# A change to a kernel

A Trainium2 kernel in raw Bass. Each change is traced through the code before it is run; then its result is given, and at the end why.

## The inputs

From the reference program:

~~~python
D_MODEL = 2048
BATCH = 1
SEQ = 512
DEPTH = 1
MEM_LEN = 256
A_HEADS = 6
A_HEAD_DIM = 128
A_KV_RANK = 256
IDX_HEADS = 16
IDX_DIM = 64
TOPK_MAX = 256
Q_BLOCK = 128
B_HEADS = 12
B_KV_HEADS = 2
B_HEAD_DIM = 64
WINDOW = 128
BAND_BLOCK = 128
C_HEADS = 4
C_HEAD_DIM = 128
NUM_BUCKETS = 32
MAX_DISTANCE = 128
EPS = 1e-6
A_WIDTH = A_HEADS * A_HEAD_DIM
B_WIDTH = B_HEADS * B_HEAD_DIM
B_KV_WIDTH = B_KV_HEADS * B_HEAD_DIM
C_WIDTH = C_HEADS * C_HEAD_DIM
N_BRANCH = 3
IN_SIZES = (A_WIDTH, A_KV_RANK, IDX_HEADS * IDX_DIM, IDX_DIM, IDX_HEADS, A_WIDTH,
            B_WIDTH, B_KV_WIDTH, B_KV_WIDTH, B_WIDTH,
            C_WIDTH, C_WIDTH,
            N_BRANCH * D_MODEL)
IN_COLS = sum(IN_SIZES)
HEAD_DIM = 64
MIX_WIDTH = D_MODEL
N_HEADS_A = (MIX_WIDTH // 2) // HEAD_DIM
N_HEADS_B = (MIX_WIDTH // 2) // HEAD_DIM
WIDTH_A = N_HEADS_A * HEAD_DIM
WIDTH_B = N_HEADS_B * HEAD_DIM
IN_WIDTH = 4 * WIDTH_A + 4 * WIDTH_B
T5_MAX_DISTANCE = 1024
GRID_W = 64
NA_ROWS = 8
def setup_inputs(seed=0):
    out = dict(first_inputs(seed))
    for name, value in second_inputs(seed + 1).items():
        if name != "x":
            out[name + "_2"] = value
    return out
def setup_inputs(seed=0):
    import zlib
    import numpy as np
    out = dict(_drawn_inputs(seed))
    spreads = {}
    factors = {'norm_g': 4.299,
     'kv_norm_g': 8.0,
     'idx_k_ln_g': 7.492,
     'idx_k_ln_b': 8.0,
     'q_norm_a': 8.0,
     'k_norm_a': 8.0,
     'q_norm_b': 8.0,
     'k_norm_b': 8.0,
     'sinks_b': 27.52,
     'mem_norm_g': 8.0,
     'q_norm_c': 8.0,
     'k_norm_c': 8.0,
     'gate_bias': 8.0,
     't5_bias_2': 7.757,
     'na_rpb_2': 6.154,
     'ln_bias_2': 2.842}
    for name, (base, spread) in spreads.items():
        noise = np.random.default_rng([zlib.crc32(name.encode()), seed]).standard_normal(out[name].shape)
        drawn = base * np.exp(spread * noise) if base else spread * noise
        out[name] = __import__('jax').numpy.asarray(drawn.astype(out[name].dtype))
    for name, factor in factors.items():
        out[name] = (out[name] * factor).astype(out[name].dtype)
    return out
~~~

## The kernel

This version passes the check below. Parts that the changes do not touch are left out, as marked.

~~~python
from contextlib import ExitStack
import numpy as np
import concourse.bass as bass
from concourse import mybir
F32 = mybir.dt.float32
F32R = mybir.dt.float32r
ACT = mybir.ActivationFunctionType
ALU = mybir.AluOpType
AX = mybir.AxisListType
P = 128
D, T, MEM = 2048, 512, 256
KT = D // P
# ... lines 13 to 28 left out
G_UP, G_WO, G_IN2, G_OUT2 = 52, 60, 68, 100
# ... lines 30 to 94 left out
def build_kernel(nc, wst, xt_in, mem_in, par_in, con_in, pos_in, tab1_in, tab2_in, rpb_in, lng_in, lnb_in, out):
# ... lines 96 to 113 left out
    with ctx:
# ... lines 115 to 322 left out
        def split_hi(act, c, s, early=False):
            act.wait_ge(w_loaded[s], 8 * (c - s) - 16)
            act.wait_ge(chunk_used, c - 3 if early else c - 1)
            act.activation(w_hi[s][:], w_raw[s][:], ACT.Copy).then_inc(hi_ready, 1)
        def split_lo(dve, c, s):
            dve.wait_ge(hi_ready, c + 1)
            dve.tensor_tensor(w_lo[s][:], w_raw[s][:], w_hi[s][:].bitcast(F32), ALU.subtract).then_inc(lo_ready, 1)
# ... lines 330 to 380 left out
        PARTS_1 = ((0, 3), (3, 6), (6, 10), (10, 14), (14, 15), (15, 16))
        PARTS_2 = ((0, 4), (4, 8), (14, 15), (8, 10), (10, 14), (15, 16))
# ... lines 383 to 416 left out
        def _(sp):
# ... lines 418 to 458 left out
            with sp.Fori(G_IQ, G_OUT2 + 1) as g:
# ... lines 460 to 465 left out
            def load_y(n):
                k0, k1 = PARTS_2[Y_LOADS[n]]
                sp.dma_start(o_raw[:, k0:k1, :], y_d[k0:k1].rearrange("n p t -> p n t")).then_inc(y_loaded[n], 16)
            sp.wait_ge(chunk_used, 2 * G_OUT2 - 1)
# ... lines 470 to 473 left out
            last_weights(2 * G_OUT2 + 2)
            sp.wait_ge(chunk_used, 2 * G_OUT2)
# ... lines 476 to 479 left out
            for c in range(2 * G_OUT2 + 3, 2 * N_GROUPS):
# ... lines 481 to 494 left out
        def _(pe):
# ... lines 496 to 797 left out
            def up_group(j, first=False):
                for s in range(2):
                    chunk_ready(pe, 2 * j + (2 * G_UP + s))
                    for kt in range(CK):
                        k = CK * s + kt
                        if first:
                            parts_split(pe, k, PARTS_1, 0)
# ... lines 805 to 930 left out
            def y_split(pe, k):
                for n, (k0, k1) in enumerate(PARTS_2):
                    if k == k0:
                        pe.wait_ge(oh_s, len(PARTS_1) + n + 1)
                        pe.wait_ge(olo_s, len(PARTS_1) + n + 1)
# ... lines 936 to 947 left out
            def early_products(c, kts):
                if 0 in kts:
                    chunk_ready(pe, 2 * G_OUT2 + c)
# ... lines 951 to 967 left out
            def out_group(n_out, s):
# ... lines 969 to 979 left out
                for c in range(4):
# ... lines 981 to 990 left out
                    if not early:
                        chunk_ready(pe, 2 * G_OUT2 + 4 * n_out + c)
# ... lines 993 to 997 left out
            for b in range(TB):
# ... lines 999 to 1004 left out
                for c in range(4):
                    if b == 0:
                        chunk_ready(pe, 2 * G_OUT2 + 12 + c)
# ... lines 1008 to 1015 left out
        def _(act):
# ... lines 1017 to 1079 left out
            split_hi(act, 8, 0, early=True)
            act.wait_ge(rs_s, 3)
            act.activation(ssk[:, 8:16], ssk[:, 0:8], ACT.Sqrt).then_inc(rt_s, 1)
            split_hi(act, 9, 1, early=True)
# ... lines 1084 to 1087 left out
            for c in (9, 10, 11):
                if c > 9:
                    split_hi(act, c, c % 2)
                for i in range(4 * (c - 8), 4 * (c - 8) + 4):
                    tr_hi(i)
            split_hi(act, 12, 0)
            act.wait_ge(w_loaded[1], 16 * 5)
            copy(ik_hi_w[:], w_raw[1][:]).then_inc(hi_ready, 1)
            def hi2(g):
                split_hi(act, 2 * g + 1, 1)
                split_hi(act, 2 * g + 2, 0)
# ... lines 1099 to 1111 left out
            split_hi(act, 14, 0)
# ... lines 1113 to 1128 left out
            split_hi(act, 2 * G_IQ, 0)
            kv_out(1)
            split_hi(act, 2 * G_IQ + 1, 1)
# ... lines 1132 to 1137 left out
            split_hi(act, 2 * G_IQ + 2, 0)
            root(4, 24)
            split_hi(act, 2 * G_IQ + 3, 1)
            iq_out(G_IQ, 0)
            split_hi(act, 2 * G_IQ + 4, 0)
            root(5, 8)
            split_hi(act, 2 * G_IQ + 5, 1)
            iq_out(G_IQ + 1, 1)
            split_hi(act, 2 * G_IQ + 6, 0)
            split_hi(act, 2 * G_IQ + 7, 1)
            iq_out(G_IQ + 2, 0)
            split_hi(act, 2 * G_IQ + 8, 0)
# ... lines 1150 to 1182 left out
            def idx_act(i, last=False):
                for par in range(2):
                    g, t = 2 * i + (G_MIX + par), 2 * i + par
                    for e in range(2):
# ... lines 1187 to 1192 left out
                        split_hi(act, 2 * g + (1 + e), 1 - e)
# ... lines 1194 to 1234 left out
            def mix_item(kind, it0, i, par, last=False):
                it = 2 * i + (it0 + par)
                g = 2 * i + (G_MIX + 6 + it0 + par)
                for hs in range(4):
                    if hs == 0:
                        split_hi(act, 2 * g + 1, 1)
                    att_act(kind, it, hs, params[:, bass.ds(4 * i + (PAR["sink"][0] + 2 * par), 2)] if kind == "B" else None, last)
                    if hs == 2:
                        split_hi(act, 2 * g + 2, 0)
                if last:
                    act.wait_ge(o_ready, 18)
                    for p in range(2):
                        part_hi(PARTS_1, p, 1)
                mix_out(g, i, par, 6 + it0)
            for kind, it0, n in (("B", 2, ITEMS_B), ("C", 8, ITEMS_C), ("A", 12, ITEMS_A)):
                with act.Fori(0, n // 2 - (kind == "A")) as i:
                    for par in range(2):
                        mix_item(kind, it0, i, par)
            for par in range(2):
                mix_item("A", 12, ITEMS_A // 2 - 1, par, last=(par == 1))
            for p in range(2, 4):
                part_hi(PARTS_1, p, 1)
            split_hi(act, 2 * G_UP + 1, 1)
            for p in range(4, 6):
                part_hi(PARTS_1, p, 1)
            def up_hi_out(j):
                act.wait_ge(up_ch, 5 * j + 5)
                copy(act_a[0][:, bass.ds(2 * j, 2), :], m_acc[:], scale=0.5).then_inc(up_hi, 1)
            split_hi(act, 2 * G_UP + 2, 0)
            up_hi_out(0)
            with act.Fori(1, 8) as j:
                hi2(j + G_UP)
                up_hi_out(j)
            with act.Fori(0, 4) as i:
                for s in range(2):
                    g = 2 * i + (G_WO + s)
                    hi2(g)
                    act.wait_ge(x1f_s, 4 * i + (2 * s + 6))
                    copy(act_b[0][:, bass.ds(4 * i + 2 * s, 2), :], stage[s][:]).then_inc(x1h_s, 1)
            def exp2(kind, step, cc):
                u, w = unit_of(step, cc), 512 if kind == "A2" else 256
                slot, off = at2(kind, cc)
                for e in range(2):
                    pr = prob[:, 2 * slot + e, off:off + w]
                    act.wait_ge(m2_ready, 2 * u + (e + 1))
                    act.activation(pr, pr, ACT.Exp, bias=nmx[:, cc, e:e + 1], accum_out=rs[:, cc, e:e + 1]).then_inc(e2_ready, 1)
            def last_hi(k, par):
                act.wait_ge(o2_ready, k + 1)
                copy(act_b[0][:, k, :], o_st[par][:]).then_inc(oh_s, 1)
            def y_hi(p):
                k0, k1 = PARTS_2[p]
                act.wait_ge(y_loaded[Y_LOADS.index(p)], 32)
                copy(act_b[0][:, k0:k1, :], o_raw[:, k0:k1, :]).then_inc(oh_s, 1)
            def pair_step(step, par, kind, before, new, final=False):
                for cc in range(4):
                    g = 2 * step + (G_IN2 + cc // 2)
                    if kind:
                        split_hi(act, 2 * g + (cc % 2 + 1), 1 - cc % 2)
                        if cc % 2 == 0:
                            for c in (cc, cc + 1):
                                exp2(kind, step, c)
                    if new:
                        if not kind:
                            split_hi(act, 2 * g + (cc % 2 + 1), 1 - cc % 2)
                        if cc == 1:
                            summed(g)
                            dst, src = q_rows(new, qkvg[1 - par][0][:], bank[0][:])
                            copy(dst, src)
                            dst, src = q_rows(new, q_raw[new == "N2"][:], bank[0][:])
                            copy(dst, src).then_inc(ev_act, 1)
                        elif cc == 3:
                            if final:
                                for p in range(2):
                                    y_hi(p)
                            summed(g)
                            if not (isinstance(step, int) and step == 0):
                                act.wait_ge(ev_dve, evac_dve(step - 1, 1))
                            act.activation(th_2[:, par, :], bank[in2_banks(kind, cc)[1]][:], ACT.Tanh, scale=0.5).then_inc(ev_act, 1)
            pair_step(0, 1, None, None, "A2")
            pair_step(1, 0, "A2", None, "A2")
            with act.Fori(0, 3) as i:
                pair_step(2 * i + 2, 1, "A2", "A2", "A2")
                pair_step(2 * i + 3, 0, "A2", "A2", "A2")
            pair_step(8, 1, "A2", "A2", "N2")
            pair_step(9, 0, "M2", "A2", "N2")
            with act.Fori(0, 2) as i:
                pair_step(2 * i + 10, 1, "M2", "M2", "N2")
                pair_step(2 * i + 11, 0, "M2", "M2", "N2")
            pair_step(14, 1, "M2", "M2", "N2")
            pair_step(15, 0, "M2", "M2", "N2", final=True)
            split_hi(act, 2 * G_OUT2 + 1, 1)
            for c in range(4):
                exp2("M2", 16, c)
            last_hi(14, 0)
# ... lines 1329 to 1334 stand in the diff
                act.wait_ge(w_loaded[c % 2], 8 * (2 * G_OUT2 + c - c % 2) - 16)
                act.wait_ge(chunk_used, 2 * G_OUT2 + (12 if c == 15 else 11))
                act.activation(last_hi_w[c - 12][:], w_raw[c % 2][:], ACT.Copy).then_inc(hi_ready, 1)
            def rows_out(n_out):
                for c in range(1 if n_out else 3, 5):
# ... lines 1340 to 1346 stand in the diff
                        last_split_hi(c)
                act.wait_ge(chunk_used, 2 * G_OUT2 + 4 * n_out + 4)
                for b in range(2):
                    last = copy(z[:, b, 512 * n_out:512 * n_out + 512], bank[4 * (n_out % 2) + b][:])
                last.then_inc(ev_act, 1)
            for n_out in range(3):
                rows_out(n_out)
            for b in range(TB):
                act.wait_ge(ln_e, b + 1)
                act.activation(ssk[:, b:b + 1], rsk[:, b:b + 1], ACT.Sqrt).then_inc(rt2_s, 1)
        @block.vector
        def _(dve):
            for first, n in ((l_ready, 8), (m_ready, 8), (p_ready, 8), (pt_dve, 4), (o_ready, 2), (i_acc, 6),
                             (up_ev, 3), (up_lo, 1), (x1f_s, 4), (ev_dve, 4)):
                dve.sem_inc(first, n)
            def scaled(dst, src, by):
                return dve.tensor_scalar(dst, src, by, None, ALU.mult)
            dve.wait_ge(par_s, 16)
            def mem_lo(m, halves=(0, 1)):
                for n in halves:
                    dve.wait_ge(mh_s, 2 * m + n + 1)
                    dve.scalar_tensor_tensor(out=mem_t[1][:, 2 * m + n, :], in0=mem_raw[:, m, n * MEM:(n + 1) * MEM],
                                             scalar=pcol("mem_g", 2 * m + n), in1=mem_t[0][:, 2 * m + n, :].bitcast(F32),
                                             op0=ALU.mult, op1=ALU.subtract).then_inc(ml_s, 1)
            def first_split_lo(c, kt):
                cols = slice(512 * kt, 512 * kt + 512)
                dve.wait_ge(first_hi if kt < 3 else hi_ready, 3 * c + kt + 1 if kt < 3 else c + 1)
                dve.tensor_tensor(lo_m[c][:, cols], raw_m[c][:, cols], hi_m[c][:, cols].bitcast(F32), ALU.subtract)\
                    .then_inc(first_lo if kt < 3 else lo_ready, 1)
            def mem_out(kv):
                dve.wait_ge(chunk_used, 4 * kv + 4)
                dve.wait_ge(rs_s, 2)
                scaled((mem_kn, mem_vn)[kv][:, 0, :], bank[2 * kv][:], rstd[:, 0:1]).then_inc(ev_dve, 1)
            def rows_copied(jobs):
                for n in jobs:
                    _, _, a, b, dst = BIAS_JOBS[n]
                    dve.wait_ge(pb_s, n - n % 2 + 2)
                    dve.tensor_copy(dst, bank[n % 4][0:dst.shape[0], 0:b - a]).then_inc(pe_s, 1)
            def tr_scale(i):
                dve.wait_ge(rbc_s, 1)
                if i >= 2:
                    dve.wait_ge(tt_s, i - 1)
                    dve.wait_ge(tl_s, i - 1)
                dve.scalar_tensor_tensor(out=tr_h[i % 2][:], in0=x_raw[:, i, :], scalar=pcol("norm_g", i),
                                         in1=rbc[:], op0=ALU.mult, op1=ALU.mult).then_inc(th_s, 1)
            def tr_lo(i):
                dve.wait_ge(tt_s, i + 1)
                dve.tensor_tensor(act_a[1][:, i, :], tr_h[i % 2][:], act_a[0][:, i, :].bitcast(F32), ALU.subtract)\
                    .then_inc(tl_s, 1)
            for c in range(4):
                for kt in range(4):
                    mem_lo(2 * c + kt // 2, (kt % 2,))
                    first_split_lo(c, kt)
            def mem_split_lo(c):
                dve.wait_ge(hi_ready, c + 1)
                dve.tensor_tensor(lo_m[c % 4][:], raw_m[c % 4][:], hi_m[c % 4][:].bitcast(F32), ALU.subtract).then_inc(lo_ready, 1)
            mem_split_lo(4)
            mem_split_lo(5)
            dve.wait_ge(sq_used, 4)
            dve.tensor_copy(row_sums[0][:], bank[6][:, 0:256]).then_inc(rows_s, 1)
            mem_split_lo(6)
            dve.wait_ge(stm_s, 1)
            dve.tensor_scalar(ssq[:, 0:4], bank[5][:, 0:4], 1.0 / D, EPS, ALU.mult, ALU.add).then_inc(rs_s, 1)
            mem_split_lo(7)
            dve.wait_ge(rt_s, 1)
            dve.reciprocal(rstd[:, 0:4], ssq[:, 4:8]).then_inc(rs_s, 1)
            mem_out(0)
            dve.wait_ge(sq_used, 12)
            dve.tensor_copy(row_sums[1][:], bank[7][:, 0:256]).then_inc(rows_s, 1)
            dve.wait_ge(stx_s, 1)
            dve.tensor_scalar(ssk[:, 0:8], bank[5][:, 8:16], 1.0 / D, EPS, ALU.mult, ALU.add).then_inc(rs_s, 1)
            dve.wait_ge(rt_s, 2)
            dve.reciprocal(rsk[:, 0:8], ssk[:, 8:16]).then_inc(rs_s, 1)
            dve.wait_ge(rs_s, 4)
            for b in range(TB):
                last = scaled(rdiag[:, b, :], ident, rsk[:, 2 * b:2 * b + 1])
            last.then_inc(rd_s, 1)
            split_lo(dve, 8, 0)
            dve.wait_ge(rb_s, 1)
            dve.tensor_copy(rbc[:], bank[7][:]).then_inc(rbc_s, 1)
            tr_scale(0)
            for i in range(KT):
# ... lines 1429 to 1433 left out
                if i == 1:
                    split_lo(dve, 9, 1)
                if i == 2:
                    mem_out(1)
                if i in (6, 10):
                    split_lo(dve, 9 + i // 4, (9 + i // 4) % 2)
# ... lines 1440 to 1446 left out
            split_lo(dve, 12, 0)
# ... lines 1448 to 1454 left out
            def lo2(g):
                split_lo(dve, 2 * g + 1, 1)
                split_lo(dve, 2 * g + 2, 0)
# ... lines 1458 to 1484 left out
            split_lo(dve, 14, 0)
            dve.wait_ge(sp_h, 1)
            dve.tensor_tensor(ckv_t[1][:], ckv_f[:], ckv_t[0][:].bitcast(F32), ALU.subtract).then_inc(sp_l, 1)
            split_lo(dve, 15, 1)
# ... lines 1489 to 1513 left out
            split_lo(dve, 2 * G_IQ, 0)
            kv_out(1, range(1, TB))
            split_lo(dve, 2 * G_IQ + 1, 1)
# ... lines 1517 to 1543 left out
            split_lo(dve, 2 * G_IQ + 2, 0)
            key_sums(range(TB))
            means(24, P)
            split_lo(dve, 2 * G_IQ + 3, 1)
# ... lines 1548 to 1556 left out
            split_lo(dve, 2 * G_IQ + 4, 0)
# ... lines 1558 to 1564 left out
            split_lo(dve, 2 * G_IQ + 5, 1)
# ... lines 1566 to 1572 left out
            split_lo(dve, 2 * G_IQ + 6, 0)
            keys_out((0, 1))
            split_lo(dve, 2 * G_IQ + 7, 1)
            iq_out(G_IQ + 2, 0)
            split_lo(dve, 2 * G_IQ + 8, 0)
# ... lines 1578 to 1600 left out
            for s in range(2):
                split_lo(dve, 2 * (G_Q + s) + 1, 1)
                if s == 0:
                    mem_keys_out()
                split_lo(dve, 2 * (G_Q + s) + 2, 0)
# ... lines 1606 to 1637 left out
            def idx_dve(i, last=False):
                for par in range(2):
                    g, t = 2 * i + (G_MIX + par), 2 * i + par
                    for e in range(2):
# ... lines 1642 to 1649 left out
                        split_lo(dve, 2 * g + (1 + e), 1 - e)
# ... lines 1651 to 1734 left out
            def mix_item(kind, it0, i, par, last=False):
# ... lines 1736 to 1744 left out
                for hs in range(4):
                    att_dve(kind, it, hs, lambda: split_lo(dve, 2 * g + 1, 1), last, **kw)
                    if hs == 2:
                        split_lo(dve, 2 * g + 2, 0)
# ... lines 1749 to 1778 left out
            def part_lo(parts, p, before):
                k0, k1 = parts[p]
                dve.wait_ge(oh_s, before + p + 1)
                dve.tensor_tensor(act_b[1][:, k0:k1, :], o_raw[:, k0:k1, :], act_b[0][:, k0:k1, :].bitcast(F32),
                                  ALU.subtract).then_inc(olo_s, 1)
            for p in range(4):
                part_lo(PARTS_1, p, 0)
            split_lo(dve, 2 * G_UP + 1, 1)
            for p in range(4, 6):
                part_lo(PARTS_1, p, 0)
            def up_out(j):
# ... lines 1790 to 1795 left out
                if not (isinstance(j, int) and j == 0):
                    split_lo(dve, 2 * g + 1, 1)
# ... lines 1798 to 1801 left out
                split_lo(dve, 2 * g + 2, 0)
# ... lines 1803 to 1887 left out
                        last = dve.scalar_tensor_tensor(
                            out=ov, in0=bank[O_BANK][:, P * cb:P * cb + P].rearrange("p (r c) -> p r c", c=16),
                            scalar=0.5, in1=gv, op0=ALU.mult, op1=ALU.mult)
                last.then_inc(o2_ready, 1)
            def last_lo(k, par, n):
                dve.wait_ge(oh_s, len(PARTS_1) + n)
                dve.tensor_tensor(act_b[1][:, k, :], o_st[par][:], act_b[0][:, k, :].bitcast(F32), ALU.subtract)\
                    .then_inc(olo_s, 1)
            def beat_dve(kind, before, step, cc, par, split):
                if cc % 2 == 0:
                    if cc == 0 and kind == "A2":
                        dve.wait_ge(b2_loaded[par], bias2_count(step, par))
                    elif cc == 0:
                        dve.wait_ge(nb_ready, 2 * step - 16)
                    for c in (cc, cc + 1):
                        soft2_a(kind, step, c, par)
                    split()
                    for c in (cc, cc + 1):
                        soft2_b(kind, step, c)
                        if kind == "A2" or c % 2:
                            flip2(kind, step, c)
                else:
                    if before == ("A2" if cc == 1 else "M2"):
                        gated2(before, step - 1, 1 - par)
                    split()
            def pair_step(step, par, kind, before, new, final=False):
                for cc in range(4):
                    g = 2 * step + (G_IN2 + cc // 2)
                    split = lambda: split_lo(dve, 2 * g + (cc % 2 + 1), 1 - cc % 2)
                    if kind:
                        beat_dve(kind, before, step, cc, par, split)
                    if new:
                        if not kind:
                            split()
                        if cc == 1:
                            summed(g)
                            q_l, k_l = qk_lo(new, 1 - par)
                            q_h, k_h = qkvg[1 - par][0:2]
                            if new == "A2" and isinstance(step, int) and step == 0:
                                for s in range(2):
                                    dve.wait_ge(x1_out[s], 80)
                            dve.tensor_scalar(k_h[:], bank[1][:], HD2 ** -0.5, None, ALU.mult).then_inc(x1h_s, 1)
                            dve.wait_ge(x1h_s, step + 11)
                            dve.scalar_tensor_tensor(out=k_l[:], in0=bank[1][:], scalar=HD2 ** -0.5, in1=k_h[:].bitcast(F32),
                                                     op0=ALU.mult, op1=ALU.subtract).then_inc(ev_dve, 1)
                            dve.wait_ge(ev_act, evac_act(step, 0))
                            dve.tensor_tensor(q_l[:], q_raw[new == "N2"][:], q_h[:].bitcast(F32), ALU.subtract)\
                                .then_inc(x1l_s, 1)
                        elif cc == 3:
                            if final:
                                part_lo(PARTS_2, 0, len(PARTS_1))
                            summed(g)
                            if not (isinstance(step, int) and step < 2):
                                dve.wait_ge(v2_stored, 64 * step - 64)
                                dve.nop(nofuse=True)
                            dst, src = qkvg[1 - par][2][:], bank[in2_banks(kind, cc)[0]][:]
                            if new == "N2":
                                dst, src = dst.rearrange("p (w r c) -> p w r c", w=2, r=8), src.rearrange("p (r w c) -> p w r c", w=2, r=8)
                            dve.transpose(dst, src)
                            dve.wait_ge(ev_act, evac_act(step, 1))
                            if kind == "M2":
                                dve.wait_ge(o2_ready, step - 1)
                            dve.scalar_tensor_tensor(out=qkvg[1 - par][3][:], in0=th_2[:, par, :], scalar=1.0,
                                                     in1=bank[in2_banks(kind, cc)[1]][:], op0=ALU.add,
                                                     op1=ALU.mult).then_inc(ev_dve, 1)
            pair_step(0, 1, None, None, "A2")
            pair_step(1, 0, "A2", None, "A2")
            with dve.Fori(0, 3) as i:
                pair_step(2 * i + 2, 1, "A2", "A2", "A2")
                pair_step(2 * i + 3, 0, "A2", "A2", "A2")
            pair_step(8, 1, "A2", "A2", "N2")
            pair_step(9, 0, "M2", "A2", "N2")
            with dve.Fori(0, 2) as i:
                pair_step(2 * i + 10, 1, "M2", "M2", "N2")
                pair_step(2 * i + 11, 0, "M2", "M2", "N2")
            pair_step(14, 1, "M2", "M2", "N2")
            pair_step(15, 0, "M2", "M2", "N2", final=True)
            dve.wait_ge(nb_ready, 16)
            for cc in range(2):
                soft2_a("M2", 16, cc, 1)
# ... lines 1968 to 1983 stand in the diff
            def last_split_lo(c):
                dve.wait_ge(hi_ready, 2 * G_OUT2 + c + 1)
# ... lines 1986 to 1992 stand in the diff
                    for c in range(13, 16):
                        last_split_lo(c)
                dve.wait_ge(chunk_used, 2 * G_OUT2 + 4 * n_out + 4)
                cols = slice(512 * n_out, 512 * n_out + 512)
                for b in range(2, TB):
                    last = dve.tensor_copy(z[:, b, cols], bank[4 * (n_out % 2) + b][:])
                last.then_inc(ev_dve, 1)
                dve.wait_ge(ev_dve, EV_DVE_OUT + n_out + 1)
                dve.wait_ge(ev_act, EV_ACT_OUT + n_out + 1)
                for b in range(TB):
                    last = dve.bn_stats(st_z[:, b, 6 * n_out:6 * n_out + 6], z[:, b, cols])
                last.then_inc(st_s, 1)
            for n_out in range(3):
                rows_out(n_out)
            dve.wait_ge(ln_loaded, 32)
            for b in range(TB):
                dve.wait_ge(blk_done, b + 1)
                dve.bn_stats(st_z[:, b, 18:24], bank[4 + b][:]).then_inc(st_s, 1)
                dve.wait_ge(st_s, b + 4)
                dve.bn_aggr(mv[:, b, :], st_z[:, b, :]).then_inc(ln_s, 1)
                dve.wait_ge(ln_s, 2 * b + 1)
                dve.tensor_scalar(rsk[:, b:b + 1], mv[:, b, 1:2], LN_EPS, None, ALU.add).then_inc(ln_e, 1)
                dve.scalar_tensor_tensor(out=z[:, b, 0:1536], in0=z[:, b, 0:1536], scalar=mv[:, b, 0:1],
                                         in1=ln_g[:, 0:1536], op0=ALU.subtract, op1=ALU.mult)
                dve.scalar_tensor_tensor(out=z[:, b, 1536:2048], in0=bank[4 + b][:], scalar=mv[:, b, 0:1],
                                         in1=ln_g[:, 1536:2048], op0=ALU.subtract, op1=ALU.mult).then_inc(ln_m, 1)
                dve.wait_ge(rt2_s, b + 6)
                dve.reciprocal(rsk[:, b:b + 1], ssk[:, b:b + 1]).then_inc(ln_s, 1)
                dve.wait_ge(ln_s, 2 * b + 2)
                dve.wait_ge(ln_m, b + 1)
                for c0, c1 in OUT_PIECES[b]:
                    dve.scalar_tensor_tensor(out=z[:, b, c0:c1], in0=z[:, b, c0:c1], scalar=rsk[:, b:b + 1],
                                             in1=ln_b[:, c0:c1], op0=ALU.mult, op1=ALU.add).then_inc(ln_v, 1)
        @block.gpsimd
        def _(pool):
            pool.memset(warm[:], 0.0).then_inc(warm_s, 1)
            pool.wait_ge(ev_act, 5)
            pool.wait_ge(ev_dve, 6)
            for h in range(HEADS_C):
                pool.dma_start(v_d[6 + h, :, 0:256].rearrange("p (b c) -> p b c", c=P),
                               mem_vn[:, :, h * P:(h + 1) * P]).then_inc(kst_v, 16)
            for n, done in enumerate(staged_out + o_out + x1_out + y_out):
                pool.dma_start(first_d[n:n + 1, :], con_in[n:n + 1, 0:16]).then_inc(done, 16)
            def bias_rows(dst, src):
                pool.dma_start(dst.ap(), src.unsqueeze(1).to_broadcast(list(dst.shape))).then_inc(brow_out, 16)
            pool.wait_ge(ev_dve, 7)
            for j in range(ITEMS_B):
                pool.dma_start(v_d[j].rearrange("p (b c) -> p b c", c=P),
                               bkv_n[:, :, 64 + 64 * (j // 3):192 + 64 * (j // 3)]).then_inc(kst_v, 16)
            pool.wait_ge(kv_act, 8)
            pool.wait_ge(kv_dve, 8)
            for h in range(HEADS_A):
                pool.dma_start(v_d[10 + h].rearrange("p (b c) -> p b c", c=P),
                               v_nat[:, :, h * P:(h + 1) * P]).then_inc(kst_v, 16)
            def tiles(dst, i):
                return dst[bass.ds(i, 2)].rearrange("n p t -> p n t")
            def iq_store(g):
                pool.wait_ge(ev_act, g)
                pool.wait_ge(ev_dve, g)
                pool.dma_start(iq_d[2 * (g - G_IQ):2 * (g - G_IQ) + 2].rearrange("n p t -> p n t"), stage[g % 2][:])\
                    .then_inc(staged_out[g % 2], 16)
            pool.wait_ge(pe_s, 6)
            iq_store(G_IQ)
            bias_rows(rows_a, rows_1a[:])
            pool.wait_ge(sp_o, 3)
            for j in range(ITEMS_B):
                pool.dma_start(k_d[j], kt_b[:, j // 3, :]).then_inc(kst_k, 16)
            iq_store(G_IQ + 1)
            bias_rows(rows_b, rows_1b[:])
            iq_store(G_IQ + 2)
            bias_rows(rows_2d, rows_2[:])
            pool.wait_ge(sp_o, 7)
            for h in range(HEADS_A):
                pool.dma_start(k_d[10 + h], kt_a[:, h, :]).then_inc(kst_k, 16)
            iq_store(G_IQ + 3)
            bias_rows(rows_n, rpb_in.rearrange("h r c -> h (r c)"))
            pool.wait_ge(sp_o, 8)
            for h in range(HEADS_C):
                pool.dma_start(k_d[6 + h, :, 0:256], kt_c[:, h, :]).then_inc(kst_k, 16)
            pool.wait_ge(kst_v, 256)
# ... lines 2073 to 2162 left out
            for p in range(4):
                load_part(o_d, PARTS_1, p)
# ... lines 2165 to 2167 left out
            load_part(o_d, PARTS_1, 4)
            pool.wait_ge(o_out[1], 144)
            load_part(o_d, PARTS_1, 5)
# ... lines 2171 to 2299 left out
            for n_out in range(2, 4):
                pool.wait_ge(chunk_used, 2 * G_OUT2 + 4 * n_out - 4)
# ... lines 2302 to 2353 left out
~~~

## The check

Each version is built for the chip and then run in the instruction-level simulator with its race detector on. The run must end, and the outputs must be finite and agree with the reference within bounds. A version can fail by a data race, a semaphore race, a deadlock, NaN or inf, wrong values, a read of memory that it has not written, or a refusal by the build. The simulator fills memory that was never written with NaN and refuses most reads of bytes that still belong to an earlier tile.

## Change 1, to the kernel above

~~~diff
--- before.py
+++ after.py
@@ -1329,6 +1329,7 @@
             y_hi(3)
             y_hi(4)
             split_hi(act, 2 * G_OUT2 + 2, 0)
+            split_hi(act, 2 * G_OUT2 + 3, 1)
             last_hi(15, 1)
             act.drain().then_inc(barrier, 1)
             def last_split_hi(c):
@@ -1340,7 +1341,7 @@
                     if c == 3:
                         act.wait_ge(xr_loaded[(n_out + 1) % 2], 16 * ((n_out + 1) // 2) + 80)
                         copy(xw[(n_out + 1) % 2][:], xw[(n_out + 1) % 2][:], scale=ALPHA).then_inc(x1_scaled, 1)
-                    if 4 * n_out + c < 13:
+                    if 4 * n_out + c < 13 and (n_out or c > 3):
                         split_hi(act, 2 * G_OUT2 + 4 * n_out + c, c % 2)
                 if n_out == 2:
                     for c in range(13, 16):
@@ -1968,16 +1969,17 @@
             split_lo(dve, 2 * G_OUT2 + 1, 1)
             for cc in range(2, 4):
                 soft2_a("M2", 16, cc, 1)
+            part_lo(PARTS_2, 1, len(PARTS_1))
             for cc in range(4):
                 soft2_b("M2", 16, cc)
                 if cc % 2:
                     flip2("M2", 16, cc)
-            part_lo(PARTS_2, 1, len(PARTS_1))
             gated2("M2", 15, 0)
             last_lo(14, 0, 3)
             part_lo(PARTS_2, 3, len(PARTS_1))
             part_lo(PARTS_2, 4, len(PARTS_1))
             split_lo(dve, 2 * G_OUT2 + 2, 0)
+            split_lo(dve, 2 * G_OUT2 + 3, 1)
             gated2("M2", 16, 1)
             last_lo(15, 1, 6)
             dve.drain().then_inc(barrier, 1)
@@ -1986,7 +1988,7 @@
                 dve.tensor_tensor(last_lo_w[c - 12][:], w_raw[c % 2][:], last_hi_w[c - 12][:].bitcast(F32),
                                   ALU.subtract).then_inc(lo_ready, 1)
             def rows_out(n_out):
-                for c in range(1 if n_out else 3, 5):
+                for c in range(1 if n_out else 4, 5):
                     if 4 * n_out + c < 13:
                         split_lo(dve, 2 * G_OUT2 + 4 * n_out + c, c % 2)
                 if n_out == 2:
~~~

### Trace

1. Hunks in order.
 - ACT before the barrier: adds `split_hi(act, 2 * G_OUT2 + 3, 1)`, chunk 203, slot 1. It touches `w_raw[1]`, `w_hi[1]`, `w_loaded[1]`, `chunk_used` and `hi_ready`.
 - ACT `rows_out`: the condition gains `and (n_out or c > 3)`.
 - DVE: `part_lo(PARTS_2, 1, ...)` moves ahead of the `soft2_b` loop (`act_b[1][:, 4:8, :]`, `oh_s`, `olo_s`).
 - DVE before `gated2("M2", 16, 1)`: adds `split_lo(dve, 203, 1)` (`w_lo[1]`, `lo_ready`).
 - DVE `rows_out(0)`: starts at c = 4 instead of 3.

2. Is each chunk split exactly once, in order? ACT before: 201, 202, barrier, then n_out 0 with c = 3, 4 gives 203, 204. ACT after: 201, 202, 203, barrier, then c = 3 fails the new condition and c = 4 gives 204. For n_out = 1, c = 1..4 gives 205..208. For n_out = 2, c = 1..4 gives 209..212, and `last_split_hi` takes 213..215. DVE has the same list, since `range(4, 5)` yields 204. The c = 3 scaling of `xw` remains outside the altered condition. Counts `hi_ready` and `lo_ready` keep their meaning.

3. Can the new split overwrite live weights? `split_hi` for 203 waits `w_loaded[1]` at 8·202 − 16 = 1600 and `chunk_used` at 202. The latter means chunks 0..201 are finished, and 201 was the previous holder of slot 1. DVE waits `hi_ready` at 204, which follows the same `chunk_used` wait. Both writes are ordered behind the PE reads.

4. Does moving `part_lo(1)` overwrite something PE still reads? Part 1 is k 4..7 of `act_b[1]`, formerly the second input projection's low operand. The last projection is g = 100 + 30 + 1 = 131, chunks 262 and 263 in that numbering.
 Correction: G_IN2 is 68, so g = 68 + 31 = 99 and its chunks are 198 and 199. At cc = 3 the split is chunk 200, whose `split_hi` waits `chunk_used` 199, so chunk 198 (k 0..7) is finished. DVE also runs `summed(g)` in that beat. The moved write is later than all of it, so k 4..7 is free.

5. Can the moved wait stall in a circle? It needs `oh_s >= 6 + 1 + 1 = 8`, given by `y_hi(1)` inside `pair_step(15, final=True)`. ACT issues that before `exp2("M2", 16, c)`. `soft2_b` consumes those exponentials (`e2_ready`, as far as the names show), so DVE already depended on ACT being past `y_hi(1)`. The `olo_s` order stays part 0 = 7, part 1 = 8, `last_lo(14)` = 9, parts 3 and 4 = 10 and 11, `last_lo(15)` = 12. This matches the `n + 1` waits in `y_split`.

6. Does the earlier split of 203 deadlock? ACT now needs chunk 201 finished before `last_hi(15, 1)`, and DVE needs it before `gated2("M2", 16, 1)` and its barrier increment. Previously 202 needed only chunk 200 finished. Four k-tiles per output chunk put 201 on k 4..7, which is part 1: `oh_s` 8 and `olo_s` 8, both given well before this point. Nothing in k 4..7 needs k 15. PE's `early_products(c, kts)` takes a chunk index c, with `chunk_ready(pe, 2 * G_OUT2 + c)`, so products beyond chunk 200 appear to run early. Its call sites and the point where `chunk_used` reaches 202 are left out. If that point sat behind the barrier or behind `gated2("M2", 16, 1)`, the run would hang. No printed line puts it there.

7. Can the raw weights of 203 arrive in time? SP leaves `sp.wait_ge(chunk_used, 200)` and then loops from `2 * G_OUT2 + 3`. Its first trip is 203, which needs slot 1's raw data consumed by 201's split, done earlier on both engines. Lines 476–479 and the loop's waits are left out; no printed line shows a barrier wait ahead of this load.

8. Do neighbouring instructions share an operand unordered? The added ACT split sits between a slot 0 split and the `act_b[0][:, 15, :]` copy. The added DVE split reads `w_hi[1]` after a semaphore and writes `w_lo[1]`, which `gated2` does not touch. Types and shapes are those of the other splits, so no new operand kind or space arises.

9. Forecast: the arithmetic closes everywhere. The riskiest new access is the write of `w_hi[1]` for chunk 203, closed by `act.wait_ge(chunk_used, c - 1)` at 202. The remaining risk is a hang on that same wait, should PE finish 201 only after the barrier. The printed lines favour chunk 201 being finished early, so a pass is expected.

Verdict before the run: it passes the check (chance of passing: 69 in 100).

### Result

The version passed the check. It also gave the right result on a Trainium2 chip.

## Why change 1 passed

A near version deadlocked:

~~~text
DeadlockException: Deadlock detected!
simulate(): machine quiescent with 11 timeline(s) still parked — deadlock:
  Core 0: ACT waits for SP, SP waits for DVE, DVE waits for ACT.
  The program has branches, so an instruction said to be still to come may never run.
  Core 0: ACT is stuck at I-10584 (EventSemaphore, just before kernel.py:326): w_loaded1 (Sem101) is 1616 and must be >= 1632. SP I-319 (DMACopy, kernel.py:465) would add 16, but SP is stuck at it; 4 more instructions would add to it.
[cut]
~~~

From that version to this one:

~~~diff
--- before.py
+++ after.py
@@ -1342,5 +1342,5 @@
                         act.wait_ge(xr_loaded[(n_out + 1) % 2], 16 * ((n_out + 1) // 2) + 80)
                         copy(xw[(n_out + 1) % 2][:], xw[(n_out + 1) % 2][:], scale=ALPHA).then_inc(x1_scaled, 1)
-                    if 4 * n_out + c < 13 and n_out + c > 3:
+                    if 4 * n_out + c < 13 and (n_out or c > 3):
                         split_hi(act, 2 * G_OUT2 + 4 * n_out + c, c % 2)
                 if n_out == 2:
~~~

The delicate place is the handover of chunk 203 from `rows_out(0)` to the code before the barrier, because each engine must still split every chunk once, in the same order. On ACT `4 * n_out + c < 13 and (n_out or c > 3)` drops only c = 3 of n_out = 0. On DVE `range(1 if n_out else 4, 5)` drops the same one. Both then run 204, 205..208 and 209..212, after the added split of 203.

The near version had `n_out + c > 3`, which also drops c = 1 and 2 of n_out = 1 and c = 1 of n_out = 2: chunks 205, 206 and 209. After 204, ACT goes to 207, whose wait is 8·(207 − 1) − 16 = 1632. The message shows this wait, with `w_loaded1` at 1616, the value for 205. DVE still splits 205 and waits `hi_ready` 206, while ACT has given 205. SP likely waits for that low split before refilling slot 1 with 207; its wait is left out. This is the printed cycle ACT, SP, DVE. The rule comes from the code: `split_lo` counts every earlier high split, so ACT may not skip a chunk alone.

The trace in hindsight. Step 2 decided it: its lists, 204, 205..208, 209..212 and 213..215, recount correctly and are what the near version broke.

Step 4 is false where it gives "g = 100 + 30 + 1 = 131": `G_IN2` is 68, so g is 99 and the chunks are 198 and 199, as its own correction says.

Step 5 rested on the names in left-out `soft2_b`. Steps 6 and 7 rested on the left-out call sites of `early_products` and the left-out SP waits. The pass settles that in the simulator the wait for `chunk_used` 202 before the barrier is met and that the weights of 203 arrive; the right result on the chip shows no harm there either.

To carry over. When a split is moved out of a loop whose semaphore targets are computed from the chunk number, list the chunks that each engine still handles on every trip, and check that the new guard removes only the moved one, on both engines.
